# A change to a kernel

A Trainium2 kernel in Tile for eight cores. Each change is traced through the code before it is run; then its result is given, and at the end why.

## The inputs

From the reference program:

~~~python
D_MODEL = 2048
BATCH = 1
SEQ = 1024
DEPTH = 1
GRID_W = 64
CTX_LEN = 256
D_MIX = D_MODEL
DIFF_HEADS = 8
DIFF_HEAD_DIM = 64
DIFF_V_DIM = 2 * DIFF_HEAD_DIM
ATT_W = DIFF_HEADS * DIFF_V_DIM
CONV_W = D_MIX - ATT_W
CONV_K = 31
Q_BLOCK = 128
ROPE_BASE = 10000.0
EPS = 1e-6
Q0 = 0
K0 = Q0 + DIFF_HEADS * 2 * DIFF_HEAD_DIM
V0 = K0 + DIFF_HEADS * 2 * DIFF_HEAD_DIM
GA0 = V0 + ATT_W
U0 = GA0 + ATT_W
GC0 = U0 + 2 * CONV_W
IN_W = GC0 + CONV_W
kernel_name = "hybrid_diffattn_conformer_dit_layer"
_drawn_inputs = setup_float32
def setup_float32(seed: int = 0) -> dict:
    key = jax.random.key(0)
    ks = jax.random.split(key, 24)
    f32 = jnp.float32
    nrm = lambda k, s, sc: (jax.random.normal(k, s, f32) * sc)
    d = DIFF_HEAD_DIM
    return {
        "x": nrm(ks[0], (BATCH, SEQ, D_MODEL), 1.0),
        "c": nrm(ks[1], (BATCH, D_MODEL), 1.0),
        "ctx": nrm(ks[2], (BATCH, CTX_LEN, D_MODEL), 1.0),
        "c_ctx": nrm(ks[3], (D_MODEL,), 1.0),
        "w_ada": nrm(ks[4], (DEPTH, D_MODEL, 3 * D_MODEL), 0.5 * D_MODEL ** -0.5),
        "b_ada": nrm(ks[5], (DEPTH, 3 * D_MODEL), 0.02),
        "norm_g": 1.0 + nrm(ks[6], (DEPTH, D_MODEL), 0.02),
        "w_in": nrm(ks[7], (DEPTH, D_MODEL, IN_W), D_MODEL ** -0.5),
        "q_norm_g": 1.0 + nrm(ks[8], (DEPTH, d), 0.02),
        "k_norm_g": 1.0 + nrm(ks[9], (DEPTH, d), 0.02),
        "lam_q1": nrm(ks[10], (DEPTH, d), 0.1),
        "lam_k1": nrm(ks[11], (DEPTH, d), 0.1),
        "lam_q2": nrm(ks[12], (DEPTH, d), 0.1),
        "lam_k2": nrm(ks[13], (DEPTH, d), 0.1),
        "sub_norm_g": 1.0 + nrm(ks[14], (DEPTH, DIFF_V_DIM), 0.02),
        "conv_w": nrm(ks[15], (DEPTH, CONV_K, CONV_W), CONV_K ** -0.5),
        "conv_b": nrm(ks[16], (DEPTH, CONV_W), 0.02),
        "conv_ln_g": 1.0 + nrm(ks[17], (DEPTH, CONV_W), 0.02),
        "conv_ln_b": nrm(ks[18], (DEPTH, CONV_W), 0.02),
        "w_out": nrm(ks[19], (DEPTH, D_MIX, D_MODEL), D_MIX ** -0.5),
    }
def setup_float32(seed=0):
    import zlib
    import numpy as np
    out = dict(_drawn_inputs(seed))
    spreads = {}
    factors = {'ctx': 3.704,
     'b_ada': 4.06,
     'norm_g': 8.0,
     'q_norm_g': 8.0,
     'k_norm_g': 8.0,
     'lam_q1': 64.0,
     'lam_k1': 5.545,
     'lam_q2': 64.0,
     'lam_k2': 49.32,
     'sub_norm_g': 30.56,
     'conv_b': 24.275,
     'conv_ln_g': 34.859,
     'conv_ln_b': 35.274}
    for name, (base, spread) in spreads.items():
        noise = np.random.default_rng([zlib.crc32(name.encode()), seed]).standard_normal(out[name].shape)
        drawn = base * np.exp(spread * noise) if base else spread * noise
        out[name] = __import__('jax').numpy.asarray(drawn.astype(out[name].dtype))
    for name, factor in factors.items():
        out[name] = (out[name] * factor).astype(out[name].dtype)
    return out
def setup_inputs():
    return {k: jnp.asarray(v).astype(jnp.bfloat16) for k, v in setup_float32(0).items()}
~~~

## The kernel

This version passes the check below.

~~~python
import math
import ml_dtypes
import numpy as np
from concourse import mybir, bass
BF = mybir.dt.bfloat16
F32 = mybir.dt.float32
ACTF = mybir.ActivationFunctionType
ALU = mybir.AluOpType
AX = mybir.AxisListType
GROUPS = [list(range(8))]
EPS = 1e-6
OSC = 2.0 ** -40
OCL = 2.0 ** 58
FMAX = 3.4028234663852886e38
def input_shard_spec():
    ax = ("core_a", "core_b", "hbm")
    return {"ctx": (None, ax, None)}
def _rope_tables():
    pos = np.arange(1024)
    row = (pos // 64).astype(np.float32)
    col = (pos % 64).astype(np.float32)
    inv = (10000.0 ** (-np.arange(16, dtype=np.float32) / 16)).astype(np.float32)
    ar = row[:, None] * inv
    ac = col[:, None] * inv
    ang = np.concatenate([ar, ar, ac, ac], axis=-1)
    cos = np.cos(ang)
    sin = np.sin(ang)
    sgn = np.where((np.arange(64) % 32) < 16, -1.0, 1.0).astype(np.float32)
    f = lambda a: np.ascontiguousarray(a.reshape(8, 128, 64).transpose(1, 0, 2)).astype(ml_dtypes.bfloat16)
    return f(cos), f(sin * sgn)
def kernel(tc, ins, outs):
    nc = tc.nc
    out = outs[0]
    sync = nc.sync
    pe, dve, act, pool = nc.tensor, nc.vector, nc.scalar, nc.gpsimd
    x, ctx, w_in, w_ada = ins["x"], ins["ctx"], ins["w_in"], ins["w_ada"]
    pid = nc.sync.partition_id()
    cosn, sinn = _rope_tables()
    ident_d = nc.inline_tensor(np.eye(128, dtype=np.float32).astype(ml_dtypes.bfloat16), name="c_ident")
    cos_d = nc.inline_tensor(cosn, name="c_cos")
    sin_d = nc.inline_tensor(sinn, name="c_sin")
    i4_d = nc.inline_tensor(np.tile(np.eye(32, dtype=np.float32), (4, 1)).astype(ml_dtypes.bfloat16), name="c_i4")
    from contextlib import ExitStack
    NOSYNC = mybir.DependencyInfo(mybir.DependencyClass.NoSync, mybir.DependencyReason.DATA)
    SYNC = mybir.DependencyInfo(mybir.DependencyClass.Sync, mybir.DependencyReason.DATA)
    with ExitStack() as es:
        sbp = es.enter_context(tc.sbuf_pool(name="sb", bufs=1))
        KB = 1024
        org = dict(base=0, early=94 * KB, late=94 * KB)
        org["pa"] = org["early"] + 33 * KB + 512
        org["pb"] = org["pa"] + 24 * KB
        org["atA"], org["atB"] = org["pa"], org["pb"]
        lim = dict(base=94 * KB, early=33 * KB + 512, late=33 * KB + 512, pa=24 * KB, pb=44 * KB, atA=24 * KB, atB=44 * KB)
        cur = {k: 0 for k in org}
        class Alloc:
            def tile(self, shape, dt, name, reg="base"):
                n = 4 if dt == F32 else 2
                for d in shape[1:]:
                    n *= d
                n = (n + 31) // 32 * 32
                o = org[reg] + cur[reg]
                cur[reg] += n
                assert cur[reg] <= lim[reg], (reg, name, cur[reg])
                return sbp.tile(shape, dt, name=name, offset=o)
        sb = Alloc()
        wk = es.enter_context(tc.sbuf_pool(name="wk", bufs=2))
        X = sb.tile([128, 24576], BF, name="X")
        xall = [X[:, j * 4096:(j + 1) * 4096].rearrange("p (r k t) -> p r k t", r=8, k=4) for j in range(4)]
        call = X[:, 16384:20480].rearrange("p (r k t) -> p r k t", r=8, k=16)
        oall = [X[:, t * 2048:(t + 1) * 2048].rearrange("p (r c) -> p r c", r=8) for t in range(8)]
        cvall = [X[:, 16384 + n * 4096:20480 + n * 4096].rearrange("p (r c) -> p r c", r=8) for n in range(2)]
        adag = [sb.tile([128, 8, 16], F32, name=f"adag{j}") for j in range(4)]
        stg = sb.tile([128, 8, 16], F32, name="stg")
        atall = [sb.tile([128, 8, 128], BF, name=f"atall{t}") for t in range(8)]
        shared = [t[:] for t in (X, *adag, stg, *atall)]
        NS = 5 + 4 + 1 + 2 + 8 + 8
        cc = es.enter_context(tc.collective(replica_groups=GROUPS, shared_outs=shared, sems=NS))
        sems = list(cc.sems)
        st_i = [0]
        def bcast(dst, src, pat="R p f -> S p R f"):
            s = sems[st_i[0]]
            st_i[0] += 1
            inc = cc.remote_dma_broadcast_einops(dst, src, remote_sem=s, repeat=pat)
            cc.wait_inc(s, inc, acquire=[dst])
        es.enter_context(tc.manual_schedule())
        mh = sb.tile([128, 16], F32, name="mh")
        dve.memset(mh[:], -0.5)
        warm = sb.tile([128, 1], F32, name="warm")
        act.activation(warm[:], mh[:, 0:1], ACTF.Tanh)
        xt = sb.tile([128, 2048], BF, name="xt", reg="early")
        ct = sb.tile([32, 2048], BF, name="ct", reg="early")
        wad = [sb.tile([128, 2, 2, 512], BF, name=f"wad{j}", reg="early") for j in range(4)]
        Ec = sb.tile([4, 128], BF, name="Ec")
        Eb = sb.tile([48, 128], BF, name="Eb")
        ident = sb.tile([128, 128], BF, name="ident")
        cosT = sb.tile([128, 8, 64], BF, name="cosT")
        sinT = sb.tile([128, 8, 64], BF, name="sinT")
        qg = sb.tile([128, 2, 64], BF, name="qg")
        sync.dma_start(out=xt[:, 0:1024], in_=x[0, bass.ds(pid * 128, 128), 0:1024])
        sync.dma_start(out=xt[:, 1024:2048], in_=x[0, bass.ds(pid * 128, 128), 1024:2048])
        act.dma_start(out=ident[:], in_=ident_d[:, :])
        act.dma_start(out=ct[:], in_=ctx[0, :, :])
        sync.dma_start(out=Ec[0:2, :], in_=ins["c"][0, bass.ds(pid * 256, 256)].rearrange("(k p) -> k p", p=128))
        sync.dma_start(out=Ec[2:4, :], in_=ins["c_ctx"][bass.ds(pid * 256, 256)].rearrange("(k p) -> k p", p=128))
        wav = w_ada[0, :, :].rearrange("r (h c) -> r h c", h=3)
        def load_wad(j):
            for k in range(2):
                sync.dma_start(out=wad[j][:, k, :, :], in_=wav[bass.ds(pid * 256 + k * 128, 128), 0:2, j * 512:(j + 1) * 512])
        load_wad(0)
        load_wad(1)
        sync.dma_start(out=Eb[0:32, :], in_=ins["b_ada"][0, 0:4096].rearrange("(t p) -> t p", p=128))
        sync.dma_start(out=Eb[32:48, :], in_=ins["norm_g"][0, :].rearrange("(t p) -> t p", p=128))
        sync.dma_start(out=cosT[:], in_=cos_d[:, :, :])
        sync.dma_start(out=sinT[:], in_=sin_d[:, :, :])
        sync.dma_start(out=qg[:, 0, :], in_=ins["q_norm_g"][0, :].partition_broadcast(128))
        sync.dma_start(out=qg[:, 1, :], in_=ins["k_norm_g"][0, :].partition_broadcast(128))
        ones1 = sb.tile([128, 128], BF, name="ones1")
        dve.memset(ones1[:], 1.0)
        def rsq(o, i, n):
            pool.tensor_tensor(o, i, mh[0:o.shape[0], 0:n], ALU.pow)
        pp_ = es.enter_context(tc.psum_pool(name="pp", bufs=1))
        A = [pp_.tile([128, 512], F32, name=f"A{t}", offset=t * 2048) for t in range(8)]
        if True:
            junk = sb.tile([128, 2048], BF, name="junk", reg="early")
            ssx = sb.tile([128, 8], F32, name="ssx")
            h0, h1 = slice(0, 1024), slice(1024, 2048)
            act.activation(junk[:, h0], xt[:, h0], ACTF.Square, accum_out=ssx[:, 0:1])
            dve.scalar_tensor_tensor(junk[:, h1], xt[:, h1], 1.0, xt[:, h1], ALU.mult, ALU.mult, accum_out=ssx[:, 1:2])
            dx = sb.tile([128, 128], BF, name="dx")
            dc = sb.tile([32, 32], BF, name="dc")
            def rstd(j, n_, d_):
                v = ssx[0:n_, 4 + j:5 + j]
                dve.tensor_scalar(v, ssx[0:n_, 2 * j:2 * j + 1], ssx[0:n_, 2 * j + 1:2 * j + 2], None, ALU.add)
                dve.tensor_scalar(v, v, 1.0 / 2048, EPS, ALU.mult, ALU.add)
                rsq(v, v, 1)
                dve.tensor_scalar(d_[:], ident[0:n_, 0:n_], v, None, ALU.mult)
            rstd(0, 128, dx)
            xg = sb.tile([128, 16, 128], BF, name="xg", reg="early")
            cg = sb.tile([128, 16, 32], BF, name="cg", reg="early")
            gates = []
            bc = lambda j: bcast(xall[j].rearrange("p r k t -> p r (k t)"), xg[:, j * 4:j * 4 + 4, :].rearrange("p k t -> p (k t)"))
            def xpose(j):
                for k in range(4):
                    kk = j * 4 + k
                    pe.matmul(A[j][:, k * 128:(k + 1) * 128], lhsT=xt[:, kk * 128:(kk + 1) * 128], rhs=dx[:], start=True, stop=True)
                ev = act.copy if j % 2 else dve.tensor_copy
                gates.append(ev(xg[:, j * 4:j * 4 + 4, :], A[j][:].rearrange("p (k t) -> p k t", k=4)))
            def cpose():
                for kk in range(16):
                    pe.matmul(A[4][:, kk * 32:kk * 32 + 32], lhsT=ct[:, kk * 128:(kk + 1) * 128], rhs=dc[:], start=True, stop=True)
                act.copy(cg[:], A[4][:].rearrange("p (k t) -> p k t", k=16))
            pE = A[5][:, 0:32].bitcast(BF)
            pe.transpose(pE[:, 0:4], Ec[:], ident[0:4, 0:4])
            ep = sb.tile([128, 52], F32, name="ep")
            cf = sb.tile([128, 8], F32, name="cf")
            ch = sb.tile([128, 2, 2], BF, name="ch")
            act.activation(cf[:, 0:4], pE[:, 0:4], ACTF.Tanh, scale=0.5)
            dve.tensor_scalar(cf[:, 4:8], pE[:, 0:4], 0.5, None, ALU.mult)
            dve.scalar_tensor_tensor(ch[:].rearrange("p s k -> p (s k)"), cf[:, 0:4], 1.0, cf[:, 4:8], ALU.add, ALU.mult)
            xpose(0)
            bc(0)
            adas = sb.tile([128, 4, 16], F32, name="adas")
            wvg = sb.tile([128, 16, 4, 128], BF, name="wvg", reg="pa")
            win = w_in[0, :, :].rearrange("(k p) (s c) -> p k s c", p=128, c=1024)
            def load_w(j, gate):
                for sgm in range(4):
                    ld = sync.dma_start(out=wvg[:, j * 4:j * 4 + 4, sgm, :], in_=win[:, j * 4:j * 4 + 4, sgm, bass.ds(pid * 128, 128)])
                    if sgm == 0:
                        tc.add_manual_dep(ld.ins, gate.ins.name, SYNC, reason="weights behind the exchange")
            def ada_part(j):
                pa_ = A[6 if j == 0 else 7][:, j * 64:j * 64 + 16]
                for h in range(2):
                    for i in range(4):
                        for k in range(2):
                            c0 = (h * 4 + i) * 2
                            pe.matmul(pa_[:, c0:c0 + 2], lhsT=wad[j][:, k, h, i * 128:(i + 1) * 128], rhs=ch[:, :, k],
                                      start=(k == 0), stop=(k == 1))
                e = dve.tensor_copy(adas[:, j, :], pa_)
                bcast(adag[j][:], adas[:, j, :])
                return e
            ada = sb.tile([128, 2, 16, 2], F32, name="ada")
            Am = sb.tile([128, 16, 2], F32, name="Am")
            def ada_fin(j):
                js = slice(4 * j, 4 * j + 4)
                dve.tensor_reduce(ada[:, :, js, :].rearrange("p h i s -> p h (i s)"), adag[j][:].rearrange("p r (h i) -> p h i r", h=2), AX.X, ALU.add)
                dve.tensor_tensor(ada[:, :, js, :], ada[:, :, js, :],
                                  ep[:, 0:32].rearrange("p (h k) -> p h k", h=2)[:, :, js].unsqueeze(3).to_broadcast([128, 2, 4, 2]), ALU.add)
                dve.scalar_tensor_tensor(Am[:, js, :], ada[:, 1, js, :], 1.0, ep[:, 32 + 4 * j:36 + 4 * j].unsqueeze(2).to_broadcast([128, 4, 2]), ALU.add, ALU.mult)
            load_w(0, gates[0])
            load_wad(2)
            e0 = ada_part(0)
            xpose(1)
            bc(1)
            load_w(1, e0)
            load_wad(3)
            e1 = ada_part(1)
            xpose(2)
            xpose(3)
            bc(2)
            load_w(2, e1)
            pE2 = A[5][:, 256:320].bitcast(BF)
            pe.transpose(pE2[:, 0:48], Eb[:], ident[0:48, 0:48])
            dve.tensor_copy(ep[:, 0:48], pE2[:, 0:48])
            act.activation(junk[0:32, h0], ct[:, h0], ACTF.Square, accum_out=ssx[0:32, 2:3])
            dve.scalar_tensor_tensor(junk[0:32, h1], ct[:, h1], 1.0, ct[:, h1], ALU.mult, ALU.mult, accum_out=ssx[0:32, 3:4])
            rstd(1, 32, dc)
            cpose()
            for i in range(8):
                pe.matmul(A[5][:], lhsT=ident[:], rhs=xt[:, 0:512], start=True, stop=True)
            dve.tensor_scalar(qg[:, 0, :], qg[:, 0, :], 0.125, None, ALU.mult)
            Cg = sb.tile([128, 8, 4, 64], BF, name="Cg")
            Sg = sb.tile([128, 8, 4, 64], BF, name="Sg")
            for i in range(2):
                g_ = qg[:, i, :]
                for m in range(2):
                    dve.tensor_tensor(Cg[:, :, 2 * i + m, :], cosT[:], g_.unsqueeze(1).to_broadcast([128, 8, 64]), ALU.mult)
                for h in range(2):
                    for gg in range(2):
                        so, sg_ = gg * 32 + h * 16, gg * 32 + (1 - h) * 16
                        dve.tensor_tensor(Sg[:, :, 2 * i, so:so + 16], sinT[:, :, so:so + 16],
                                          g_[:, sg_:sg_ + 16].unsqueeze(1).to_broadcast([128, 8, 16]), ALU.mult)
                dve.tensor_copy(Sg[:, :, 2 * i + 1, :], Sg[:, :, 2 * i, :])
            hT = sb.tile([128, 16, 1024], BF, name="hT", reg="pb")
            hc = sb.tile([128, 16, 256], BF, name="hc", reg="pa")
            kT = sb.tile([128, 1280], BF, name="kT")
            qz = [sb.tile([128, 1024], BF, name=f"qz{m}") for m in range(2)]
            dve.memset(qz[0][64:128, :], 0.0)
            dve.memset(qz[1][0:64, :], 0.0)
            def mods(j):
                ada_fin(j)
                for k in range(4 * j, 4 * j + 4):
                    dve.tensor_scalar(hT[:, k, :].rearrange("p (r t) -> p r t", r=8), xall[j][:, :, k - 4 * j, :],
                                      Am[:, k, 0:1], ada[:, 0, k, 0:1], ALU.mult, ALU.add)
            def mm1(t, k):
                pe.matmul(A[t][:], lhsT=hT[:, k, t * 128:(t + 1) * 128],
                          rhs=wvg[:, k, :, :].rearrange("p a b -> p (a b)"), start=(k == 0), stop=(k == 15))
            mods(0)
            e2 = None
            for k in range(4):
                for t in range(7):
                    mm1(t, k)
                if k == 1:
                    e2 = ada_part(2)
                    bc(3)
                    load_w(3, e2)
            subg = sb.tile([128, 128], BF, name="subg")
            sync.dma_start(out=subg[:], in_=ins["sub_norm_g"][0, :].partition_broadcast(128))
            lamt = sb.tile([128, 4, 64], BF, name="lamt")
            for i, n in enumerate(("lam_q1", "lam_k1", "lam_q2", "lam_k2")):
                sync.dma_start(out=lamt[:, i, :], in_=ins[n][0, :].partition_broadcast(128))
            W = {}
            for sgm, nm_ in ((5, "ug"), (4, "ua"), (6, "gc")):
                W[nm_] = sb.tile([128, 16, 128], BF, name=f"w_{nm_}", reg="pb")
                sync.dma_start(out=W[nm_][:], in_=win[:, :, sgm, bass.ds(pid * 128, 128)])
            ada_part(3)
            bcast(call.rearrange("p r k t -> p r (k t)"), cg[:].rearrange("p k t -> p (k t)"))
            mods(1)
            for k in range(4):
                mm1(7, k)
            for k in range(4, 8):
                for t in range(8):
                    mm1(t, k)
            mods(2)
            for k in range(8, 12):
                for t in range(8):
                    mm1(t, k)
            vt = sb.tile([128, 10, 128], BF, name="vt")
            G = sb.tile([128, 8, 128], BF, name="G", reg="late")
            rq = sb.tile([128, 8, 4], F32, name="rq")
            nrq = sb.tile([128, 8, 2], F32, name="nrq")
            def rstd4(p, n, dst):
                sq = wk.tile([128, 256], BF, name="sq")
                act.activation(sq[:, 0:n * 64], p[:, 0:n * 64], ACTF.Square, scale=0.125)
                dve.tensor_reduce(dst, sq[:, 0:n * 64].rearrange("p (a b) -> p a b", b=64), AX.X, ALU.add)
                pool.tensor_scalar(dst, dst, EPS, None, ALU.add)
                rsq(dst, dst, n)
            t3s = {}
            def postA(t):
                p = A[t]
                sq = wk.tile([128, 256], BF, name="sq")
                act.activation(sq[:], p[:, 0:256], ACTF.Square, scale=0.125)
                th = wk.tile([128, 128], BF, name="th")
                act.activation(th[:], p[:, 384:512], ACTF.Tanh, scale=0.5)
                t1 = wk.tile([128, 256], BF, name="t1")
                t2 = wk.tile([128, 256], BF, name="t2")
                t3 = wk.tile([128, 256], BF, name="t3")
                gt = wk.tile([128, 128], BF, name="gt")
                act.copy(vt[:, 2 + t, :], p[:, 256:384])
                dve.tensor_tensor(t1[:], p[:, 0:256], Cg[:, t, :, :].rearrange("p a b -> p (a b)"), ALU.mult)
                dst = rq[:, t, :]
                dve.tensor_reduce(dst, sq[:].rearrange("p (a b) -> p a b", b=64), AX.X, ALU.add)
                pool.tensor_scalar(dst, dst, EPS, None, ALU.add)
                rsq(dst, dst, 4)
                pv_ = p[:, 0:256].rearrange("p (g h i) -> p g h i", h=2, i=16)
                tv_ = t2[:].rearrange("p (g h i) -> p g h i", h=2, i=16)
                sv_ = Sg[:, t, :, :].rearrange("p a (g h i) -> p (a g) h i", h=2, i=16)
                for h in range(2):
                    dve.tensor_tensor(tv_[:, :, h, :], pv_[:, :, 1 - h, :], sv_[:, :, h, :], ALU.mult)
                dve.scalar_tensor_tensor(gt[:], th[:], 1.0, p[:, 384:512], ALU.add, ALU.mult)
                pool.tensor_tensor(G[:, t, :], gt[:], subg1[:], ALU.mult)
                dve.tensor_tensor(t3[:], t1[:], t2[:], ALU.add)
                for m in range(2):
                    sl = slice(128 + m * 64, 192 + m * 64)
                    dve.tensor_scalar(t3[:, sl], t3[:, sl], rq[:, t, 2 + m:3 + m], None, ALU.mult)
                t3s[t] = t3
            def postB(t):
                t3 = t3s[t]
                pT = A[t][:, 0:128].bitcast(BF)
                pe.transpose(pT[:, 0:128], t3[:, 0:128], ident[:])
                pe.transpose(pT[:, 128:256], t3[:, 128:256], ident[:])
                tsl = slice(t * 128, (t + 1) * 128)
                act.copy(qz[0][0:64, tsl], pT[0:64, 0:128])
                act.copy(qz[1][64:128, tsl], pT[64:128, 0:128])
                dve.tensor_copy(kT[:, 256 + t * 128:384 + t * 128], pT[:, 128:256])
            mods(3)
            for k in range(16):
                act.activation(hc[:, k, :].rearrange("p (r t) -> p r t", r=8), call[:, :, k, :], ACTF.Identity,
                               scale=Am[:, k, 1:2], bias=ada[:, 0, k, 1:2])
            subg1 = sb.tile([128, 128], BF, name="subg1")
            dve.tensor_scalar(subg1[:], subg[:], 0.4, None, ALU.mult)
            for t in range(8):
                for k in range(12, 16):
                    mm1(t, k)
                if t < 2:
                    postA(t)
                if t == 4:
                    postB(0)
                    postA(2)
                if t == 7:
                    postB(1)
                    postA(3)
        cnt = {"f": 0, "a": 0}
        def bank(b, nm_, shape=(128, 512), dt=F32, n=1):
            cnt[nm_] = cnt.get(nm_, 0) + 1
            return pp_.tile(list(shape), dt, name=f"{nm_}{cnt[nm_]}", offset=b * 2048)
        rot = [None]
        def pst(*a):
            if rot[0] is not None:
                b = rot[0]
                rot[0] = (b + 1) % 3
            else:
                b = 0
            return bank(b, "fb")
        def ab(shape=(128, 512), dt=F32):
            b = 1 + cnt["a"] % 2
            cnt["a"] += 1
            return bank(b, "ab", shape, dt)
        kks = {}
        def ctxA(t):
            p = pst()
            for k in range(16):
                pe.matmul(p[:, 0:256], lhsT=hc[:, k, t * 128:(t + 1) * 128],
                          rhs=wvg[:, k, 1:3, :].rearrange("p a b -> p (a b)"), start=(k == 0), stop=(k == 15))
            rk = wk.tile([128, 2], F32, name="rk")
            rstd4(p, 2, rk[:])
            act.copy(vt[:, t, :], p[:, 128:256])
            kk_ = wk.tile([128, 2, 64], BF, name="kk_")
            for m in range(2):
                dve.scalar_tensor_tensor(kk_[:, m, :], p[:, m * 64:(m + 1) * 64], rk[:, m:m + 1], qg[:, 1, :], ALU.mult, ALU.mult)
            kks[t] = kk_
        def ctxB(t):
            pT = bank(t, "cb", (128, 128), BF)
            pe.transpose(pT[:], kks[t][:].rearrange("p a b -> p (a b)"), ident[:])
            act.copy(kT[:, t * 128:(t + 1) * 128], pT[:])
        L = sb.tile([32, 128], BF, name="L")
        i4 = sb.tile([128, 32], BF, name="i4")
        bgt = sb.tile([1, 256], BF, name="bgt")
        for i, n in enumerate(("conv_b", "conv_ln_g", "conv_ln_b")):
            sync.dma_start(out=L[i:i + 1, :], in_=ins[n][0:1, bass.ds(pid * 128, 128)])
        sync.dma_start(out=L[3:19, :], in_=ins["c"][0, :].rearrange("(k p) -> k p", p=128))
        sync.dma_start(out=i4[:], in_=i4_d[:, :])
        sync.dma_start(out=bgt[:], in_=ins["b_ada"][:, bass.ds(pid * 256 + 4096, 256)])
        cwr = sb.tile([31, 128], BF, name="cwr")
        sync.dma_start(out=cwr[:], in_=ins["conv_w"][0, :, bass.ds(pid * 128, 128)])
        wgt = sb.tile([128, 16, 256], BF, name="wgt", reg="late")
        sync.dma_start(out=wgt[:], in_=w_ada[0, :, bass.ds(pid * 256 + 4096, 256)].rearrange("(k p) c -> p k c", p=128))
        def proj(seg, n):
            p = pst()
            for k in range(16):
                pe.matmul(p[:], lhsT=W[seg][:, k, :], rhs=hT[:, k, n * 512:n * 512 + 512], start=(k == 0), stop=(k == 15))
            return p
        yp = sb.tile([128, 1056], BF, name="yp", reg="late")
        dve.memset(yp[:, 0:15], 0.0)
        dve.memset(yp[:, 1039:1056], 0.0)
        Y4 = sb.tile([128, 4, 1052], BF, name="Y4", reg="late")
        cv = sb.tile([128, 1024], BF, name="cv", reg="late")
        cq = sb.tile([128, 1024], BF, name="cq", reg="late")
        gcs = sb.tile([128, 1024], BF, name="gcs", reg="late")
        cvT = sb.tile([128, 1024], BF, name="cvT", reg="late")
        sts = sb.tile([128, 16], F32, name="sts")
        st = sb.tile([128, 16], F32, name="st")
        mr = sb.tile([128, 16], F32, name="mr")
        v8 = sb.tile([128, 8], F32, name="v8")
        mhi = sb.tile([128, 16], BF, name="mhi")
        mlo = sb.tile([128, 16], BF, name="mlo")
        gate = sb.tile([128, 256], BF, name="gate", reg="late")
        sgs = {}
        def ug(n):
            pg = proj("ug", n)
            sgs[n] = wk.tile([128, 512], BF, name="sg")
            act.activation(sgs[n][:], pg[:], ACTF.Tanh, scale=0.5)
        def ua(n):
            pa_ = proj("ua", n)
            sg = sgs[n]
            dve.scalar_tensor_tensor(yp[:, 15 + n * 512:15 + n * 512 + 512], sg[:], 1.0, pa_[:], ALU.add, ALU.mult)
        def shuffle():
            for g in range(4):
                for s_ in range(4):
                    sync.dma_start(out=Y4[s_ * 32:(s_ + 1) * 32, g, :], in_=yp[g * 32:(g + 1) * 32, s_:s_ + 1052])
        def conv(n):
            p = pst()
            for j in range(8):
                for g in range(4):
                    pe.matmul(p[g * 32:(g + 1) * 32, :], lhsT=DW[:, g * 8 + j, :], rhs=Y4[:, g, n * 512 + 4 * j:n * 512 + 4 * j + 512],
                              start=(j == 0), stop=(j == 7), tile_position=(0, g * 32))
            sl = slice(n * 512, n * 512 + 512)
            act.activation(cv[:, sl], p[:], ACTF.Identity, bias=lc[:, 0:1])
            act.activation(cq[:, sl], p[:], ACTF.Square, bias=lc[:, 0:1])
        def stats():
            p = pst()
            for t in range(8):
                pe.matmul(p[:, t:t + 1], lhsT=cv[:, t * 128:(t + 1) * 128], rhs=ones1[:, 0:1], start=True, stop=True)
                pe.matmul(p[:, 8 + t:9 + t], lhsT=cq[:, t * 128:(t + 1) * 128], rhs=ones1[:, 0:1], start=True, stop=True)
            dve.tensor_copy(sts[:], p[:, 0:16])
            bcast(stg[:], sts[:])
        def gconv(n):
            p = proj("gc", n)
            sg = wk.tile([128, 512], BF, name="sg")
            act.activation(sg[:], p[:], ACTF.Tanh, scale=0.5)
            dve.scalar_tensor_tensor(gcs[:, n * 512:n * 512 + 512], sg[:], 1.0, p[:], ALU.add, ALU.mult)
        def lnstat():
            dve.tensor_reduce(st[:], stg[:].rearrange("p r t -> p t r"), AX.X, ALU.add)
            dve.tensor_scalar(st[:], st[:], 1.0 / 1024, None, ALU.mult)
            dve.tensor_tensor(v8[:], st[:, 0:8], st[:, 0:8], ALU.mult)
            dve.tensor_tensor(v8[:], st[:, 8:16], v8[:], ALU.subtract)
            dve.tensor_scalar(v8[:], v8[:], 0.0, EPS, ALU.max, ALU.add)
            rsq(mr[:, 8:16], v8[:], 8)
            dve.tensor_tensor(mr[:, 0:8], st[:, 0:8], mr[:, 8:16], ALU.mult)
            dve.tensor_copy(mhi[:], mr[:])
            dve.tensor_tensor(mlo[:], mr[:], mhi[:], ALU.subtract)
        def lnorm(n):
            sl = slice(n * 512, n * 512 + 512)
            for c0, op in ((8, ALU.mult), (0, ALU.subtract)):
                pp2 = pst()
                for i in range(4):
                    c = c0 + n * 4 + i
                    o = pp2[:, i * 128:(i + 1) * 128]
                    pe.matmul(o, lhsT=mhi[:, c:c + 1].to_broadcast([128, 128]), rhs=ident[:], start=True, stop=False)
                    pe.matmul(o, lhsT=mlo[:, c:c + 1].to_broadcast([128, 128]), rhs=ident[:], start=False, stop=True)
                dve.tensor_tensor(cq[:, sl], (cv if c0 else cq)[:, sl], pp2[:], op)
            th = wk.tile([128, 512], BF, name="sg")
            act.activation(th[:], cq[:, sl], ACTF.Tanh, scale=cvf[:, 0:1], bias=cvf[:, 1:2])
            ln = wk.tile([128, 512], BF, name="ln")
            dve.tensor_scalar(ln[:], cq[:, sl], cvf[:, 2:3], cvf[:, 3:4], ALU.mult, ALU.add)
            dve.scalar_tensor_tensor(ln[:], th[:], 1.0, ln[:], ALU.add, ALU.mult)
            dve.tensor_tensor(cvT[:, sl], ln[:], gcs[:, sl], ALU.mult)
            bcast(cvall[n], cvT[:, sl])
        def gatef():
            ct16 = sb.tile([128, 16], F32, name="ct16")
            act.activation(ct16[:], lc[:, 3:19], ACTF.Tanh, scale=0.5)
            c16h = sb.tile([128, 16], F32, name="c16h")
            dve.tensor_scalar(c16h[:], lc[:, 3:19], 0.5, None, ALU.mult)
            sc16 = sb.tile([128, 16], BF, name="sc16")
            dve.scalar_tensor_tensor(sc16[:], ct16[:], 1.0, c16h[:], ALU.add, ALU.mult)
            pgt = pst()
            for k in range(16):
                pe.matmul(pgt[:, 0:256], lhsT=sc16[:, k:k + 1].to_broadcast([128, 128]), rhs=wgt[:, k, :], start=(k == 0), stop=False)
            pe.matmul(pgt[:, 0:256], lhsT=ones1[0:1, :], rhs=bgt[:], start=False, stop=True)
            act.copy(gate[:], pgt[:, 0:256])
        wout = sb.tile([128, 16, 256], BF, name="wout", reg="atB")
        xres = sb.tile([128, 8, 256], BF, name="xres", reg="atB")
        def late_loads():
            sync.dma_start(out=wout[:], in_=ins["w_out"][0, :, bass.ds(pid * 256, 256)].rearrange("(k p) c -> p k c", p=128))
            sync.dma_start(out=xres[:], in_=x[0, :, bass.ds(pid * 256, 256)].rearrange("(t p) c -> p t c", p=128))
        Pt = [[sb.tile([128, 1280], BF, name=f"P{i}{m}", reg="atA") for m in range(2)] for i in range(2)]
        dgb = [sb.tile([128, 2, 128], BF, name=f"dg{i}", reg="atA") for i in range(2)]
        ocb = [sb.tile([128, 128], F32, name=f"oc{i}", reg="atA") for i in range(2)]
        aTb = [sb.tile([128, 10, 128], BF, name=f"aT{i}", reg="atA") for i in range(2)]
        vidx = m1off = [2, 3, 4, 5, 6, 7, 8, 9, 0, 1]
        S = bank(3, "S", (128, 2560))
        nms, dns, rs_, ats = {}, {}, {}, {}
        def scorex(t, m):
            b = (0, 1536)[m]
            for n in range(2):
                pe.matmul(S[:, b + n * 512:b + n * 512 + 512], lhsT=qz[m][:, t * 128:(t + 1) * 128],
                          rhs=kT[:, 256 + n * 512:768 + n * 512], start=True, stop=True)
        def scorec(t):
            for m in range(2):
                pe.matmul(S[:, 1024 + m * 256:1280 + m * 256], lhsT=qz[m][:, t * 128:(t + 1) * 128], rhs=kT[:, 0:256], start=True, stop=True)
        def smaxx(t, m):
            if m == 0:
                nms[t] = wk.tile([128, 6], F32, name="nm")
                dns[t] = wk.tile([128, 2], F32, name="dn")
            b = (0, 1536)[m]
            dve.tensor_reduce(nms[t][:, m:m + 1], S[:, b:b + 1024], AX.X, ALU.max)
        def smaxc(t):
            dve.tensor_reduce(nms[t][:, 2:4], S[:, 1024:1536].rearrange("p (m k) -> p m k", m=2), AX.X, ALU.max)
        def smaxf(t, m):
            nm = nms[t]
            dve.tensor_scalar(nm[:, 4 + m:5 + m], nm[:, m:m + 1], nm[:, 2 + m:3 + m], nrq[:, t, m:m + 1], ALU.max, ALU.mult)
        def sexp(t, m):
            act.activation(Pt[t % 2][m][:], S[:, m * 1280:(m + 1) * 1280], ACTF.Exp, scale=rq[:, t, m:m + 1],
                           bias=nms[t][:, 4 + m:5 + m], accum_out=dns[t][:, m:m + 1])
        def diags(t):
            r = wk.tile([128, 2], F32, name="r")
            dve.reciprocal(r[:], dns[t][:])
            sc2 = wk.tile([128, 2], F32, name="sc2")
            dve.tensor_tensor(sc2[:], r[:], lamv[:], ALU.mult)
            for m in range(2):
                dve.tensor_scalar(dgb[t % 2][:, m, :], ident[:], sc2[:, m:m + 1], None, ALU.mult)
        def aTg(t, g):
            nb = 4 if g < 2 else 2
            pt = ab()
            P, dg = Pt[t % 2], dgb[t % 2]
            for i in range(nb):
                b = g * 4 + i
                b1 = m1off[b]
                o = pt[:, i * 128:(i + 1) * 128]
                pe.matmul(o, lhsT=P[0][:, b * 128:(b + 1) * 128], rhs=dg[:, 0, :], start=True, stop=False)
                pe.matmul(o, lhsT=P[1][:, b1 * 128:(b1 + 1) * 128], rhs=dg[:, 1, :], start=False, stop=True)
            dst = aTb[t % 2][:, g * 4:g * 4 + nb, :].rearrange("p a b -> p (a b)")
            (dve.tensor_copy if g == 1 else act.copy)(dst, pt[:, 0:nb * 128])
        def pv(t):
            po = ab()
            for b in range(10):
                pe.matmul(po[:, 0:128], lhsT=aTb[t % 2][:, b, :], rhs=vt[:, vidx[b], :], start=(b == 0), stop=(b == 9))
            oc = ocb[t % 2]
            dve.tensor_scalar(oc[:], po[:, 0:128], OCL, -OCL, ALU.min, ALU.max)
            ss = wk.tile([128, 3], F32, name="ss")
            at = wk.tile([128, 128], BF, name="at")
            act.activation(at[:], oc[:], ACTF.Square, accum_out=ss[:, 0:1])
            dve.tensor_scalar(ss[:, 1:2], ss[:, 0:1], 1.0 / 128, EPS * OSC * OSC, ALU.mult, ALU.add)
            dve.tensor_scalar(ss[:, 2:3], ss[:, 0:1], FMAX * OSC * OSC, None, ALU.is_le)
            rsq(ss[:, 1:2], ss[:, 1:2], 1)
            pool.tensor_tensor(ss[:, 1:2], ss[:, 1:2], ss[:, 2:3], ALU.mult)
            ats[t] = (oc, ss, at)
        def atT(t):
            oc, ss, at = ats[t]
            dve.scalar_tensor_tensor(at[:], oc[:], ss[:, 1:2], G[:, t, :], ALU.mult, ALU.mult)
            pT = ab((128, 128), BF)
            pe.transpose(pT[:], at[:], ident[:])
            aTt = wk.tile([128, 128], BF, name="aTt")
            act.copy(aTt[:], pT[:])
            bcast(atall[t][:], aTt[:])
        def outp(t):
            pout = pst()
            n, tt = divmod(t, 4)
            for r_ in range(8):
                pe.matmul(pout[:, 0:256], lhsT=cvall[n][:, r_, tt * 128:(tt + 1) * 128], rhs=wout[:, 8 + r_, :], start=(r_ == 0), stop=False)
            for r_ in range(8):
                pe.matmul(pout[:, 0:256], lhsT=atall[t][:, r_, :], rhs=wout[:, r_, :], start=False, stop=(r_ == 7))
            ob = wk.tile([128, 256], BF, name="ob")
            dve.tensor_tensor(ob[:], pout[:, 0:256], gate[:], ALU.mult)
            dve.tensor_tensor(ob[:], ob[:], xres[:, t, :], ALU.add)
            bcast(oall[t], ob[:])
            sync.dma_start(out=out[0, t * 128:(t + 1) * 128, :], in_=oall[t].rearrange("p r c -> p (r c)"))
        rot[0] = 0
        ctxA(0)
        postB(2)
        postA(4)
        ctxA(1)
        postB(3)
        postA(5)
        ug(0)
        postB(4)
        postA(6)
        ctxB(0)
        ctxB(1)
        postB(5)
        postA(7)
        rot[0] = 0
        ua(0)
        postB(6)
        postB(7)
        dve.tensor_scalar(nrq[:], rq[:, :, 0:2], -1.0, None, ALU.mult)
        rot[0] = None
        le = sb.tile([128, 6], F32, name="le")
        lp = sb.tile([128, 2, 64], F32, name="lp")
        dve.tensor_tensor(lp[:, 0, :], lamt[:, 0, :], lamt[:, 1, :], ALU.mult)
        dve.tensor_tensor(lp[:, 1, :], lamt[:, 2, :], lamt[:, 3, :], ALU.mult)
        dve.tensor_reduce(le[:, 0:2], lp[:], AX.X, ALU.add)
        act.activation(le[:, 2:4], le[:, 0:2], ACTF.Exp)
        nlam = sb.tile([128, 1], F32, name="nlam")
        dve.tensor_tensor(nlam[:], le[:, 3:4], le[:, 2:3], ALU.subtract)
        lamv = sb.tile([128, 2], F32, name="lamv")
        dve.memset(lamv[:, 0:1], OSC)
        dve.tensor_scalar(lamv[:, 1:2], nlam[:], -0.2, OSC, ALU.add, ALU.mult)
        pL = bank(0, "pl", (128, 32), BF)
        pe.transpose(pL[:, 0:19], L[0:19, :], ident[0:19, 0:19])
        lc = sb.tile([128, 19], F32, name="lc")
        dve.tensor_copy(lc[:], pL[:, 0:19])
        cvf = sb.tile([128, 4], F32, name="cvf")
        dve.tensor_scalar(cvf[:, 0:2], lc[:, 1:3], 0.5, None, ALU.mult)
        dve.tensor_scalar(cvf[:, 2:4], lc[:, 1:3], 0.25, None, ALU.mult)
        wch = sb.tile([128, 32], BF, name="wch")
        pW = bank(0, "pw", (128, 32))
        for s_ in range(4):
            for g in range(4):
                pe.matmul(pW[s_ * 32:(s_ + 1) * 32, g * 8:g * 8 + 8], lhsT=cwr[:, g * 32:(g + 1) * 32],
                          rhs=ident[0:31, s_:s_ + 29:4], start=True, stop=True, tile_position=(0, s_ * 32))
        dve.tensor_scalar(wch[:], pW[:], 0.5, None, ALU.mult)
        DW = sb.tile([128, 32, 32], BF, name="DW", reg="late")
        dve.tensor_tensor(DW[:], i4[:].unsqueeze(1).to_broadcast([128, 32, 32]), wch[:].unsqueeze(2).to_broadcast([128, 32, 32]), ALU.mult)
        scorex(0, 0)
        scorec(0)
        scorex(0, 1)
        smaxx(0, 0)
        smaxc(0)
        smaxf(0, 0)
        sexp(0, 0)
        smaxx(0, 1)
        smaxf(0, 1)
        sexp(0, 1)
        nop = lambda: None
        F1 = [lambda: ug(1), lambda: gc_gate(), lambda: (conv(0), conv(1)), lambda: gconv(1), lambda: lnorm(1), nop, lambda: outp(1), lambda: outp(3)]
        F2 = [lambda: (ua(1), shuffle()), lambda: gconv(0), lambda: stats(), lambda: (late_loads(), lnstat(), lnorm(0)), nop, lambda: outp(0), lambda: outp(2), lambda: outp(4)]
        def gc_gate():
            gatef()
        for t in range(8):
            diags(t)
            nx = t + 1 < 8
            if nx:
                scorex(t + 1, 0)
                scorec(t + 1)
                scorex(t + 1, 1)
                smaxx(t + 1, 0)
                smaxc(t + 1)
                smaxf(t + 1, 0)
                sexp(t + 1, 0)
                smaxx(t + 1, 1)
                smaxf(t + 1, 1)
            if t > 0:
                atT(t - 1)
            F1[t]()
            if nx:
                sexp(t + 1, 1)
            aTg(t, 0)
            aTg(t, 1)
            F2[t]()
            aTg(t, 2)
            pv(t)
        outp(5)
        atT(7)
        outp(6)
        outp(7)
~~~

## The check

Each version is built for the chip and then run in the instruction-level simulator with its race detector on. The run must end, and the outputs must be finite and agree with the reference within bounds. A version can fail by a data race, a semaphore race, a deadlock, NaN or inf, wrong values, a read of memory that it has not written, or a refusal by the build. The simulator fills memory that was never written with NaN and refuses most reads of bytes that still belong to an earlier tile. Tile gives a tile its slot at its first write; tiles of one tag take their slots in the order in which the code first writes them, while other ready work may be reordered; a deadlock over slots is found when the kernel is built.

## Change 1, to the kernel above

~~~diff
--- before.py
+++ after.py
@@ -143,8 +143,8 @@
                 for k in range(4):
                     kk = j * 4 + k
                     pe.matmul(A[j][:, k * 128:(k + 1) * 128], lhsT=xt[:, kk * 128:(kk + 1) * 128], rhs=dx[:], start=True, stop=True)
-                ev = act.copy if j % 2 else dve.tensor_copy
-                gates.append(ev(xg[:, j * 4:j * 4 + 4, :], A[j][:].rearrange("p (k t) -> p k t", k=4)))
+                act.copy(xg[:, j * 4:j * 4 + 2, :], A[j][:, 0:256].rearrange("p (k t) -> p k t", k=2))
+                gates.append(dve.tensor_copy(xg[:, j * 4 + 2:j * 4 + 4, :], A[j][:, 256:512].rearrange("p (k t) -> p k t", k=2)))
             def cpose():
                 for kk in range(16):
                     pe.matmul(A[4][:, kk * 32:kk * 32 + 32], lhsT=ct[:, kk * 128:(kk + 1) * 128], rhs=dc[:], start=True, stop=True)
@@ -163,10 +163,8 @@
             wvg = sb.tile([128, 16, 4, 128], BF, name="wvg", reg="pa")
             win = w_in[0, :, :].rearrange("(k p) (s c) -> p k s c", p=128, c=1024)
             def load_w(j, gate):
-                for sgm in range(4):
-                    ld = sync.dma_start(out=wvg[:, j * 4:j * 4 + 4, sgm, :], in_=win[:, j * 4:j * 4 + 4, sgm, bass.ds(pid * 128, 128)])
-                    if sgm == 0:
-                        tc.add_manual_dep(ld.ins, gate.ins.name, SYNC, reason="weights behind the exchange")
+                ld = sync.dma_start(out=wvg[:, j * 4:j * 4 + 4, :, :], in_=win[:, j * 4:j * 4 + 4, 0:4, bass.ds(pid * 128, 128)])
+                tc.add_manual_dep(ld.ins, gate.ins.name, SYNC, reason="weights behind the exchange")
             def ada_part(j):
                 pa_ = A[6 if j == 0 else 7][:, j * 64:j * 64 + 16]
                 for h in range(2):
@@ -299,19 +297,19 @@
                 dve.scalar_tensor_tensor(gt[:], th[:], 1.0, p[:, 384:512], ALU.add, ALU.mult)
                 pool.tensor_tensor(G[:, t, :], gt[:], subg1[:], ALU.mult)
                 dve.tensor_tensor(t3[:], t1[:], t2[:], ALU.add)
+                t3s[t] = t3
+            def postB(t):
+                t3 = t3s[t]
                 for m in range(2):
                     sl = slice(128 + m * 64, 192 + m * 64)
                     dve.tensor_scalar(t3[:, sl], t3[:, sl], rq[:, t, 2 + m:3 + m], None, ALU.mult)
-                t3s[t] = t3
-            def postB(t):
-                t3 = t3s[t]
                 pT = A[t][:, 0:128].bitcast(BF)
                 pe.transpose(pT[:, 0:128], t3[:, 0:128], ident[:])
                 pe.transpose(pT[:, 128:256], t3[:, 128:256], ident[:])
                 tsl = slice(t * 128, (t + 1) * 128)
                 act.copy(qz[0][0:64, tsl], pT[0:64, 0:128])
                 act.copy(qz[1][64:128, tsl], pT[64:128, 0:128])
-                dve.tensor_copy(kT[:, 256 + t * 128:384 + t * 128], pT[:, 128:256])
+                act.copy(kT[:, 256 + t * 128:384 + t * 128], pT[:, 128:256])
             mods(3)
             for k in range(16):
                 act.activation(hc[:, k, :].rearrange("p (r t) -> p r t", r=8), call[:, :, k, :], ACTF.Identity,
@@ -323,12 +321,9 @@
                     mm1(t, k)
                 if t < 2:
                     postA(t)
-                if t == 4:
-                    postB(0)
-                    postA(2)
-                if t == 7:
-                    postB(1)
-                    postA(3)
+                if t in (4, 6):
+                    postA(t // 2)
+                    postB(t // 2 - 2)
         cnt = {"f": 0, "a": 0}
         def bank(b, nm_, shape=(128, 512), dt=F32, n=1):
             cnt[nm_] = cnt.get(nm_, 0) + 1
@@ -476,34 +471,35 @@
         dgb = [sb.tile([128, 2, 128], BF, name=f"dg{i}", reg="atA") for i in range(2)]
         ocb = [sb.tile([128, 128], F32, name=f"oc{i}", reg="atA") for i in range(2)]
         aTb = [sb.tile([128, 10, 128], BF, name=f"aT{i}", reg="atA") for i in range(2)]
-        vidx = m1off = [2, 3, 4, 5, 6, 7, 8, 9, 0, 1]
-        S = bank(3, "S", (128, 2560))
+        vidx = [2, 3, 4, 5, 6, 7, 8, 9, 0, 1]
+        m1off = list(range(10))
+        Sx = [bank(3, "Sx", (128, 1024)), bank(5, "Sx", (128, 1024))]
+        Sc = bank(7, "Sc")
         nms, dns, rs_, ats = {}, {}, {}, {}
         def scorex(t, m):
-            b = (0, 1536)[m]
             for n in range(2):
-                pe.matmul(S[:, b + n * 512:b + n * 512 + 512], lhsT=qz[m][:, t * 128:(t + 1) * 128],
+                pe.matmul(Sx[m][:, n * 512:n * 512 + 512], lhsT=qz[m][:, t * 128:(t + 1) * 128],
                           rhs=kT[:, 256 + n * 512:768 + n * 512], start=True, stop=True)
         def scorec(t):
             for m in range(2):
-                pe.matmul(S[:, 1024 + m * 256:1280 + m * 256], lhsT=qz[m][:, t * 128:(t + 1) * 128], rhs=kT[:, 0:256], start=True, stop=True)
+                pe.matmul(Sc[:, m * 256:256 + m * 256], lhsT=qz[m][:, t * 128:(t + 1) * 128], rhs=kT[:, 0:256], start=True, stop=True)
         def smaxx(t, m):
             if m == 0:
-                nms[t] = wk.tile([128, 6], F32, name="nm")
-                dns[t] = wk.tile([128, 2], F32, name="dn")
-            b = (0, 1536)[m]
-            dve.tensor_reduce(nms[t][:, m:m + 1], S[:, b:b + 1024], AX.X, ALU.max)
+                nms[t] = [wk.tile([128, 2], F32, name=f"nm{i}") for i in range(4)]
+                dns[t] = [wk.tile([128, 2], F32, name=f"dn{i}") for i in range(2)]
+            dve.tensor_reduce(nms[t][m][:, 0:1], Sx[m][:], AX.X, ALU.max)
         def smaxc(t):
-            dve.tensor_reduce(nms[t][:, 2:4], S[:, 1024:1536].rearrange("p (m k) -> p m k", m=2), AX.X, ALU.max)
+            dve.tensor_reduce(nms[t][2][:], Sc[:].rearrange("p (m k) -> p m k", m=2), AX.X, ALU.max)
         def smaxf(t, m):
-            nm = nms[t]
-            dve.tensor_scalar(nm[:, 4 + m:5 + m], nm[:, m:m + 1], nm[:, 2 + m:3 + m], nrq[:, t, m:m + 1], ALU.max, ALU.mult)
+            dve.tensor_scalar(nms[t][m][:, 1:2], nms[t][m][:, 0:1], nms[t][2][:, m:m + 1], nrq[:, t, m:m + 1], ALU.max, ALU.mult)
         def sexp(t, m):
-            act.activation(Pt[t % 2][m][:], S[:, m * 1280:(m + 1) * 1280], ACTF.Exp, scale=rq[:, t, m:m + 1],
-                           bias=nms[t][:, 4 + m:5 + m], accum_out=dns[t][:, m:m + 1])
+            for i, (src, sl) in enumerate(((Sx[m][:], slice(0, 1024)), (Sc[:, m * 256:m * 256 + 256], slice(1024, 1280)))):
+                act.activation(Pt[t % 2][m][:, sl], src, ACTF.Exp, scale=rq[:, t, m:m + 1],
+                               bias=nms[t][m][:, 1:2], accum_out=dns[t][i][:, m:m + 1])
         def diags(t):
             r = wk.tile([128, 2], F32, name="r")
-            dve.reciprocal(r[:], dns[t][:])
+            dve.tensor_tensor(r[:], dns[t][0][:], dns[t][1][:], ALU.add)
+            dve.reciprocal(r[:], r[:])
             sc2 = wk.tile([128, 2], F32, name="sc2")
             dve.tensor_tensor(sc2[:], r[:], lamv[:], ALU.mult)
             for m in range(2):
@@ -555,22 +551,22 @@
             bcast(oall[t], ob[:])
             sync.dma_start(out=out[0, t * 128:(t + 1) * 128, :], in_=oall[t].rearrange("p r c -> p (r c)"))
         rot[0] = 0
+        postA(4)
+        postB(2)
         ctxA(0)
-        postB(2)
-        postA(4)
+        postA(5)
+        postB(3)
         ctxA(1)
-        postB(3)
-        postA(5)
+        postA(6)
+        postB(4)
+        ctxB(0)
         ug(0)
-        postB(4)
-        postA(6)
-        ctxB(0)
+        postA(7)
+        postB(5)
         ctxB(1)
-        postB(5)
-        postA(7)
+        postB(6)
         rot[0] = 0
         ua(0)
-        postB(6)
         postB(7)
         dve.tensor_scalar(nrq[:], rq[:, :, 0:2], -1.0, None, ALU.mult)
         rot[0] = None
@@ -611,11 +607,10 @@
         smaxx(0, 1)
         smaxf(0, 1)
         sexp(0, 1)
+        ug(1)
         nop = lambda: None
-        F1 = [lambda: ug(1), lambda: gc_gate(), lambda: (conv(0), conv(1)), lambda: gconv(1), lambda: lnorm(1), nop, lambda: outp(1), lambda: outp(3)]
-        F2 = [lambda: (ua(1), shuffle()), lambda: gconv(0), lambda: stats(), lambda: (late_loads(), lnstat(), lnorm(0)), nop, lambda: outp(0), lambda: outp(2), lambda: outp(4)]
-        def gc_gate():
-            gatef()
+        F1 = [lambda: (ua(1), shuffle()), gatef, lambda: (conv(0), conv(1)), lambda: (lnstat(), lnorm(0)), nop, lambda: outp(1), lambda: outp(3), lambda: outp(5)]
+        F2 = [lambda: gconv(0), lambda: (gconv(1), late_loads()), stats, lambda: lnorm(1), lambda: outp(0), lambda: outp(2), lambda: outp(4), nop]
         for t in range(8):
             diags(t)
             nx = t + 1 < 8
@@ -639,7 +634,6 @@
             F2[t]()
             aTg(t, 2)
             pv(t)
-        outp(5)
+        outp(6)
         atT(7)
-        outp(6)
         outp(7)
~~~

### Trace

1. Hunks in order.
 - `xpose`: one evacuation becomes an `act.copy` of `A[j][:, 0:256]` plus a `dve.tensor_copy` of `A[j][:, 256:512]`. `gates` holds the second.
 - `load_w`: four loads become one over `0:4`.
 - `postA`/`postB`: the two k-scalings of `t3` move from A to B. The `kT` copy moves to ScalarE.
 - Main loop: `postA(2), postB(0)` at t=4 and `postA(3), postB(1)` at t=6.
 - Scores: `S` becomes `Sx[0]` (banks 3-4), `Sx[1]` (5-6) and `Sc` (7). Tags `nm0..3` and `dn0..1` appear, and `m1off` becomes 0..9.
 - Middle sequence: each `postA(t)` now precedes `postB(t-2)`.
 - F1/F2: `ug(1)`, `ua(1)`, `gconv`, `late_loads`, `lnorm` and `outp` move.
 - Tail: `outp(6)`, `atT(7)`, `outp(7)`.

2. `xpose`. For j=0, ScalarE writes `xg[:, 0:2, :]` and VectorE `xg[:, 2:4, :]`; together they cover k 0..3. For j=3 they cover 12..13 and 14..15. Could the two engines meet in bank j? The Trainium skill's PSUM page says two reads of one bank and quadrant by different engines collide, but `A[j]` is one tile and Tile orders same-bank pairs within a tensor. `bc(j)` reads all four k through the tile, so both writers are awaited. Sound.

3. `load_w`. The destination is `[128,4,4,128]`, the source `win[:, j*4:j*4+4, 0:4, ds]` has the same shape, and each run is 128 elements. The destination k, s, c are contiguous, while the source keeps four separate strides: 7168, 917504, 1024, 1. The printed loads elsewhere stay at three dims, but no page states a limit of three for a plain copy; the Trainium skill does not say. Descriptors: 128·16 = 2048 runs over 16 engines, 128 each, far below 65,535. The builder's handling of the fourth dim remains open as a lesser risk.

4. Scores. For m=0, `Pt` columns 0..1023 come from `Sx[0]` and 1024..1279 from `Sc[:, 0:256]`. For m=1 the order is now the same, x first, with `Sc[:, 256:512]`. Block b of both therefore means the same keys: b=0 is x block 0, where `vidx[0]=2`; b=9 is ctx block 1, where `vidx[9]=1`. `m1off = list(range(10))` matches. Each matmul output fits one bank of 512 fp32.

5. Softmax sums. `dn0` column m receives the x sum, `dn1` column m the ctx sum; both columns are written before `diags(t)` adds them. `nm0`/`nm1` hold max and bias, `nm2` both ctx maxima. `nm3` is never written or read, so it takes no slot. With two slots and lifetimes spanning t and t+1, these tags fit.

6. F1/F2.
 - `ua(1)` in F1[0] reads `sgs[1]`, written by `ug(1)` just before the loop.
 - `conv` in F1[2] follows `shuffle` in F1[0].
 - `lnstat` in F1[3] follows `stats` in F2[2].
 - `gcs` is filled in F2[0] and F2[1], before `lnorm(0)`.
 - `wout` overlays `hT` from `pb`; the last `hT` reader, `gconv(1)`, precedes `late_loads()` in the same lambda.
 - `outp(0)` in F2[4] follows `lnorm(0)`, `outp(4)` in F2[6] follows `lnorm(1)` in F2[3] and `atT(4)` at t=5, and `outp(5)` in F1[7] follows `atT(5)` at t=6.
 - In the tail, `outp(6)` has `atT(6)` from t=7.
 - Nothing is read early.

7. PSUM in the middle sequence. `ctxA(0)` takes bank 0, `ctxA(1)` bank 1 and `ug(0)` bank 2. `postB(0)`, `postB(1)` and `postB(2)` are issued before those banks are retaken. `ctxB(0)` uses bank 0 again after `ctxA(0)` is consumed. `Sx` and `Sc` replace `A[3]`..`A[7]` after `postB(7)`. Order holds.

8. Slots of `t3`. The pool is `tc.sbuf_pool(name="wk", bufs=2)` and the tile `t3 = wk.tile([128, 256], BF, name="t3")`, so the tag has two slots. The first write is `dve.tensor_tensor(t3[:], t1[:], t2[:], ALU.add)` inside `postA`; the last readers are the `pe.transpose` calls inside `postB`.
 - t=0: `postA(0)` puts t3(0) in slot 0.
 - t=1: `postA(1)` puts t3(1) in slot 1.
 - t=4: `postA(2)` comes first. Its add needs slot 0, still owned by t3(0), whose transposes come only in `postB(0)`, the next call.
 
 Formerly `postB(0)` preceded `postA(2)`, so two tiles were the most alive at once; now it is three.

9. Could the release still come while VectorE waits? The transpose of t3(0), columns 128:256, needs the two scalings, now in `postB`: `dve.tensor_scalar(t3[:, sl], t3[:, sl], rq[:, t, 2 + m:3 + m], None, ALU.mult)`. Those sit on VectorE behind the t3(2) add. The chain is: add t3(2) waits for release of t3(0); release waits for PE's transpose; the transpose waits for the scalings; the scalings stand behind the add in VectorE's queue. The skill's PSUM page calls the VectorE queue strict FIFO, so that is a closed cycle if code order is kept.

10. Could the builder put the scalings ahead of the add? Reordering of ready work would open the cycle. But the body runs under `es.enter_context(tc.manual_schedule())`, entered before all these instructions, which by its name keeps the written order. Its inside is not printed. The same shape returns at t=6 (`postA(3)` needs slot 1 before `postB(1)`) and in `postA(4)` before `postB(2)`, up to `postA(7)` before `postB(5)`. No later call frees a slot sooner.

11. The scores, bank map and exchange order hold. The decisive place is the third live `t3` tile against two slots, with the freeing work queued on VectorE behind the requester. On written order this does not depend on timing, and the slot cycle is expected to be found at the build. The four-dim load in `load_w` ranks second as a possible refusal. A pass would require the scheduler to lift `postB(0)`'s scalings over the blocked add. The forecast is deadlock.

Verdict before the run: it deadlocks (chance of passing: 14 in 100).

### Result

The version deadlocked.

~~~text
concourse.bass_interp.DeadlockException: Deadlock detected!
Tile t3_585 (needed by I-596, InstTensorTensor from kernel.py::299) is waiting for a slot of tag 't3' (without tag= or offset=, a tile's tag is its name) of pool 'wk' (bufs=2); all of that tag's slots are held by t3_533, t3_555.
If the tiles on a line above must be live at the same time, raise bufs= for their tag or give some of them another tag.
Core 0, ins I-597, InstTensorScalarPtr from kernel.py::305 deadlocked waiting for instruction I-596, InstTensorTensor from kernel.py::299 to start in instruction I-597
Core 0, ins I-598, InstTensorScalarPtr from kernel.py::305 deadlocked waiting for instruction I-597, InstTensorScalarPtr from kernel.py::305 to start in instruction I-598
Core 0, ins I-600, InstMatmult from kernel.py::308 deadlocked waiting for instruction I-597, InstTensorScalarPtr from kernel.py::305 to complete in instruction I-600
Core 0, ins I-600, InstMatmult from kernel.py::308 deadlocked waiting for instruction I-598, InstTensorScalarPtr from kernel.py::305 to complete in instruction I-600
Core 0, ins I-601, InstTensorCopy from kernel.py::310 deadlocked waiting for instruction I-600, InstMatmult from kernel.py::308 to complete in instruction I-601
Core 0, ins I-602, InstTensorCopy from kernel.py::311 deadlocked waiting for instruction I-600, InstMatmult from kernel.py::308 to complete in instruction I-602
Core 0, ins I-602, InstTensorCopy from kernel.py::311 deadlocked waiting for instruction I-601, InstTensorCopy from kernel.py::310 to start in instruction I-602
Core 0, ins I-603, InstTensorCopy from kernel.py::312 deadlocked waiting for instruction I-600, InstMatmult from kernel.py::308 to complete in instruction I-603
Core 0, ins I-603, InstTensorCopy from kernel.py::312 deadlocked waiting for instruction I-602, InstTensorCopy from kernel.py::311 to start in instruction I-603
Core 0, ins I-603, InstTensorCopy from kernel.py::312 deadlocked waiting f
~~~

## Trying a fix

Steps 8 and 9 found it: `t3_585` is t3(2), `t3_533` and `t3_555` are t3(0) and t3(1), I-596 is the add, I-597 the queued scaling. A third buffer would break the cycle; a ring in `sb` keeps the new order without a third `wk` slot per tag.

~~~diff
--- before.py
+++ after.py
@@ -274,4 +274,5 @@
                 rsq(dst, dst, n)
             t3s = {}
+            t3r = [sb.tile([128, 256], BF, name=f"tk{i}") for i in range(3)]
             def postA(t):
                 p = A[t]
@@ -282,5 +283,5 @@
                 t1 = wk.tile([128, 256], BF, name="t1")
                 t2 = wk.tile([128, 256], BF, name="t2")
-                t3 = wk.tile([128, 256], BF, name="t3")
+                t3 = t3r[t % 3]
                 gt = wk.tile([128, 128], BF, name="gt")
                 act.copy(vt[:, 2 + t, :], p[:, 256:384])
~~~

`postA(t)` rewrites the buffer of t-3, whose `postB` stands earlier at every call, including `postA(3)` after `postB(0)`, so no add waits for a later instruction. The three buffers take 1536 bytes; the base region then totals about 95296 of 96256. The new softmax tags and moved lambdas trace clean. The remaining risk is a fault later in the kernel that the deadlock hid. Chance of passing: 82 in 100.

The patched version was refused by the build.

~~~text
ValueError: Unable to balance aps with more than 3 dims for APs wvg_194 and w_in with shapes [128, 16, 1, 128] and [128, 4, 4, 128]; aps [[8192, 128], [128, 16], [1, 1], [1, 128]] and [[7168, 128], [917504, 4], [1024, 4], [1, 128]]
Generated at kernel.py:166
ant_traceback:   File "test.py", line 546, in test_kernel
_ret = kernel(tc, ins, outs)
File "kernel.py", line 187, in kernel
load_w(0, gates[0])
File "kernel.py", line 166, in load_w
ld = sync.dma_start(out=wvg[:, j * 4:j * 4 + 4, :, :], in_=win[:, j * 4:j * 4 + 4, 0:4, bass.ds(pid * 128, 128)])
[cut]
~~~

### A second try, on top of the first

The run does not show whether the `t3` ring works: the build now refuses `load_w`, the lesser risk that step 3 left open. In `w_in` the steps are 7168 for p, 917504 for four k, 1024 for four segments and 1 for 128 columns; none merges with its neighbour, as 4 times 1024 is not 917504 and 128 is not 1024. The `wvg` side merges k and segment into 16 steps, but the source keeps four dims and the builder balances at most three. The slice `0:4` in one load set it off. A repair must fix one dim per load. One load per segment gives 128 by 4 by 128 on both sides, the form the passing kernel used; its gate on the first load returns too. The other printed loads keep at most three dims.

~~~diff
--- before.py
+++ after.py
@@ -164,6 +164,8 @@
             win = w_in[0, :, :].rearrange("(k p) (s c) -> p k s c", p=128, c=1024)
             def load_w(j, gate):
-                ld = sync.dma_start(out=wvg[:, j * 4:j * 4 + 4, :, :], in_=win[:, j * 4:j * 4 + 4, 0:4, bass.ds(pid * 128, 128)])
-                tc.add_manual_dep(ld.ins, gate.ins.name, SYNC, reason="weights behind the exchange")
+                for sgm in range(4):
+                    ld = sync.dma_start(out=wvg[:, j * 4:j * 4 + 4, sgm, :], in_=win[:, j * 4:j * 4 + 4, sgm, bass.ds(pid * 128, 128)])
+                    if sgm == 0:
+                        tc.add_manual_dep(ld.ins, gate.ins.name, SYNC, reason="weights behind the exchange")
             def ada_part(j):
                 pa_ = A[6 if j == 0 else 7][:, j * 64:j * 64 + 16]
~~~

Each load now has three dims on both sides, exactly as in the version that passed, so the refusal goes. The `t3` ring stays: every `postA(t)` follows `postB(t-3)`, and the base region holds about 95296 of 96256 bytes. What remains unproved is everything after the build: the split `xpose` evacuation, `Sx` and `Sc`, and the moved lambdas. The walk found no early read, slot cycle or changed key order in them. Chance of passing: 84 in 100.

The patched version passed the check.

The run confirms both repairs together: the three-tile `t3` ring, and one load per segment, since the version passes the check (not run on a chip). The first try's run had the ring alone. It no longer reported the deadlock and went on to refuse a load that stood unchanged in change 1, so it did show that the slot cycle was gone, though not that the values were right. The load repair was not run alone. The key order of `P[1]` did change, and `m1off` changed with it. The patch cures both faults and keeps each `postA(t)` ahead of `postB(t - 2)`. It gives up the single four-segment load, so that hunk of `load_w` is taken back. The printed lines show no other place to mend.

## Why change 1 failed

Tile gives a tile its slot at its first write, as "The check" states, and by Tile's release rule the slot stays held until the tile's readers finish. The passing kernel was protected twice: `postB(0)` came before `postA(2)`, and the scalings sat in `postA`, ahead of the next add. With the scalings still there, the swap alone looks harmless (not run).

The second fault falls under another rule, which the build's refusal states: the access patterns of a load must balance within three dims. The passing kernel kept to it by fixing the segment in each load of `load_w`.

On a chip. The build stops while the instructions are being ordered, so no program exists and nothing reaches a chip.

The trace in hindsight. The forecast of a deadlock was right. Steps 8 and 9 decided it and hold.

Step 10 rests on left-out lines: `manual_schedule` was read by its name, "Its inside is not printed". The first message settles that doubt, because the scaling waits for the add to start.

Step 3 left the four-dim load open and step 11 ranked it second. The first result said nothing of it, but the run of the first try did: with the slot cycle gone, the build refused that load. The change thus held two faults, and the first hid the second. The patched version passed with both mended, which bears out that the remaining hunks together keep the kernel correct.

To carry over. When a change moves an allocating stage ahead of the stage that frees its tag, count the live tiles against `bufs`, and check whether the work that frees a slot stands behind the blocked first write on the same engine, or waits for work that does. When it merges several loads into one, count the dims of each side that do not merge.
